# A change to a kernel

A Trainium2 kernel in raw Bass. Each change is traced through the code before it is run; then its result is given, and at the end why.

## The inputs

From the reference program:

~~~python
D_MODEL = 1024
BATCH = 1
SEQ = 512
DEPTH = 2
HEAD_DIM = 64
MIX_WIDTH = D_MODEL
A_HEADS = 4
DIFF_QK_DIM = HEAD_DIM // 2
DIFF_V_DIM = HEAD_DIM
B_HEADS = 6
C_HEADS = 6
DILATED_PATTERNS = ((128, 1), (512, 4), (2048, 16))
Q_BLOCK = 128
ROPE_THETA = 10000.0
D_FF = 2816
CONV_WIDTH = 3
NORM_EPS = 1e-6
SUBLN_EPS = 1e-5
FORGET_BIAS_INIT = 4.0
A_Q = A_HEADS * 2 * DIFF_QK_DIM
A_K = A_HEADS * 2 * DIFF_QK_DIM
A_V = A_HEADS * DIFF_V_DIM
B_W = B_HEADS * HEAD_DIM
C_W = C_HEADS * HEAD_DIM
IN_COLS = A_Q + A_K + A_V + 3 * B_W + 3 * C_W + C_HEADS
DEPTH_2 = 1
CHUNK = 64
N_MEM = 256
D_MIX = D_MODEL
D_RNN = D_MIX // 2
D_ATT = D_MIX - D_RNN
N_RNN_BLOCKS = 8
RNN_BLOCK = D_RNN // N_RNN_BLOCKS
CONV_WIDTH_2 = 4
RG_LRU_C = 8.0
N_ATT_HEADS = 8
ATT_HEAD_DIM = D_ATT // N_ATT_HEADS
LEFT_CHUNKS = 8
BAND = (LEFT_CHUNKS + 1) * CHUNK
REL_CLIP = 128
N_XHEADS = 4
XHEAD_DIM = D_MODEL // N_XHEADS
N_GROUPS = 4
EXPERTS_PER_GROUP = 8
N_EXPERTS = N_GROUPS * EXPERTS_PER_GROUP
def setup_inputs(seed=0):
    out = dict(first_inputs(seed))
    for name, value in second_inputs(seed + 1).items():
        if name != "x":
            out[name + "_2"] = value
    return out
def setup_inputs(seed=0):
    import zlib
    import numpy as np
    out = dict(_drawn_inputs(seed))
    spreads = {}
    factors = {'g_attn': 3.802,
     'subln_g': 3.404,
     'g_mlp': 3.593,
     'conv_b': 3.867,
     'rnn_ba_2': 8.0,
     'rnn_bx_2': 4.858,
     'gn_att_w_2': 3.18,
     'ln2_w_2': 8.0,
     'mem_norm_w_2': 8.0,
     'router_group_b_2': 64.0,
     'router_expert_b_2': 38.352,
     'final_norm_w_2': 7.772,
     'ln3_w_2': 8.0}
    for name, (base, spread) in spreads.items():
        noise = np.random.default_rng([zlib.crc32(name.encode()), seed]).standard_normal(out[name].shape)
        drawn = base * np.exp(spread * noise) if base else spread * noise
        out[name] = jnp.asarray(drawn.astype(out[name].dtype))
    for name, factor in factors.items():
        out[name] = (out[name] * factor).astype(out[name].dtype)
    return out
~~~

## The kernel

This version passes the check below. Parts that the changes do not touch are left out, as marked.

~~~python
import math
from contextlib import ExitStack
import numpy as np
import concourse.bass as bass
from concourse import mybir
P = 128
T = 512
NT = T // P
D = 1024
KD = D // P
DEPTH = 2
HD = 64
A_HEADS, B_HEADS, C_HEADS = 4, 6, 6
# ... lines 14 to 29 left out
GROUPS, PER_GROUP = 4, 8
EXPERTS = GROUPS * PER_GROUP
D_EXP = 512
NR = GROUPS + EXPERTS
BLK = 128
SUB = 64
OVER = 8
BLOCKS = EXPERTS + OVER
PAD_ROW = 4096
TURN = (0, 1, 2, None, 3, 4, None, 5, 6, 7)
TURNS = len(TURN)
SPARE = {q: n for n, q in enumerate(q for q in range(TURNS) if TURN[q] is None)}
# ... lines 42 to 49 left out
SLOTS2 = IN2 + OUT2 + 16
# ... lines 51 to 85 left out
K_ID, K_ON, K_OD, K_OR, K_BO, K_RA, K_RB, K_TRI = (6 * T + P * i for i in range(8))
K_SEL = K_TRI + P
K_TOK = K_SEL + C_HEADS * P
SEL_LO, SEL_TWO = 32, 64
SEL_ROWS = SEL_LO + C_HEADS
K_EI = K_TOK + NT
K_BB = K_EI + EXPERTS
K_BASE = K_BB + OVER
# ... lines 94 to 98 left out
AX = mybir.AxisListType
# ... lines 100 to 127 left out
def build(nc, a):
    with ExitStack() as ctx:
# ... lines 130 to 136 left out
        hT, arena, S, tmp, kc = [sb(n, shape) for n, shape in shared.items()]
# ... lines 138 to 152 left out
        ident, ones, onesD = kc[:, K_ID:K_ID + P], kc[:, K_ON:K_ON + P], kc[:, K_OD:K_OD + P]
        onesR, blk64 = kc[:, K_OR:K_OR + P], kc[:, K_BO:K_BO + P]
        toep = sb("toep", [P, 2, T])
        sq = tmp[:, 0:2 * T].rearrange("p (b t) -> p b t", b=2)
        hn = tmp[:, 2 * T:4 * T].rearrange("p (b t) -> p b t", b=2)
        raw, t1 = sq, hn
# ... lines 159 to 164 left out
        std = sb("std", [P, T])
        rs = sb("rs", [P, T])
# ... lines 167 to 185 left out
        rt = sb("rt", [P, 6, NT, EXPERTS])
# ... lines 187 to 189 left out
        rsm = sb("rsm", [P, 12, NT])
        e32 = sb("e32", [P, 6, EXPERTS])
        i32 = sb("i32", [P, 2, EXPERTS], I32)
        slot_i = sb("slot_i", [P, 2, 2, NT], I32)
        slot_f = sb("slot_f", [P, 2, 2, NT])
        token = sb("token", [P, 2, NT])
        src_c = sb("src_c", [P, BLOCKS], I32)
        src_y = sb("src_y", [P, BLOCKS], I32)
        blkE = sb("blkE", [P, OVER], I32)
        blkU = sb("blkU", [P, OVER], I32)
        blkM = sb("blkM", [P, EXPERTS], I32)
        psum = ctx.enter_context(nc.psum_tensor("bank", [P, 8, 512], F32))
        bank = [psum[:, i, :] for i in range(8)]
# ... lines 203 to 215 left out
        xv = big[:, 12 * T:16 * T].rearrange("p (m c) -> p m c", m=2)
        o2 = v[:, :, T:2 * T]
        a_rec, g_rec = o2, qk[:, 4:8, :]
# ... lines 219 to 225 stand in the diff
              gpad[:, :, :].rearrange("p a t -> p (a t)")[:, 0:D], wgate[:, :, :, :].rearrange("p m c n -> p (m c n)")]
        XS = len(xs)
        xsT = xT[:, 4:8, :].rearrange("p (b k) (j c) -> p b (k j) c", b=2, c=P)
# ... lines 229 to 233 left out
        zero_rows = arena[:, 24576:24576 + D]
        last_is = toep[:, 0, :].rearrange("p (t c) -> p t c", t=NT)
        last_part = toep[:, 1, :].rearrange("p (t c) -> p t c", t=NT)
        last_of = toep[:, 1, :]
        last_bank = ((4, 6, 0, 2), (5, 7, 1, 3))
        last_x = [psum[:, last_bank[0][t]:last_bank[1][t] + 1, :].rearrange("p b c -> p (b c)") for t in range(2)]
        token_std, token_scale = small[:, 40:44], small[:, 44:48]
        y_got_t = ering[:, 3:5, :].rearrange("p r (i c) -> p (r i) c", c=D)
        fw = kc[:, 0:D]
# ... lines 243 to 249 stand in the diff
            mem_turned mem_ready conv2_ready gate_in gate_done gates_ready rec_in rec_a rec_t rec_u rec_s rec_g rec_ready router_in
            logits_out h_tok_ready h_tok_out x_tok_turned x_tok_ready logits_done group_shifted second_shifted
            sel_exp sel_ready count_done slots_in rows_found src_made
            plan_ready xe_in0 xe_in1 xe_in2 xe_in3 xe_in4 xe_turned xeT_ready w_e0 w_e1 w_e2 w_e3 w_e4 w_e5 w_o0 w_o1 w_o2
# ... lines 254 to 285 left out
        def slot_read(eng, l, i):
            if HALVES[i]:
                eng.wait_ge(s["tiles_done"], tiles(l, CUM[i + 1]))
# ... lines 289 to 307 left out
        def tiles(l, n):
            return l * TILES + TILES + n
        block = ctx.enter_context(nc.Block())
        @block.sync
        def _(sp):
# ... lines 313 to 341 left out
                    sp.wait_ge(s["tiles_done"], base(TILES, CUM[j + 1]))
# ... lines 343 to 392 left out
                        sp.wait_ge(s["tiles_done"], tiles(l, 2))
# ... lines 394 to 416 left out
            sp.wait_ge(s["setup_ready"], 1)
# ... lines 418 to 424 left out
            sp.wait_ge(s["tiles_done"], tiles(DEPTH - 1, CUM[SLOTS - DOWN_SLOTS]))
            sp.dma_start(mem_tok, a["mem_2"].rearrange("b (m p) d -> p (b m) d", p=P)).then_inc(s["mem_in"], 16)
            i = 0
            for name, n in (("w_in_2", IN2), ("xk_w_2", 4), ("w_out_2", OUT2), ("xv_w_2", 4), ("xq_w_2", 4), ("xo_w_2", 4)):
                w = a[name][0].rearrange("(k p) n -> p k n", p=P)
                for c in range(n):
                    if i < PROJ_RING:
                        slot_free(DEPTH, i)
                    else:
                        sp.wait_ge(s["tiles_done"], tiles(DEPTH, 2 * (i - PROJ_RING) + 2))
# ... lines 435 to 437 left out
            def load_part(e, slot, m, told):
                w = ew[m][bass.ds(e, 1)].rearrange("e (p k) n -> p (e k) n", k=KD if m < 2 else 4)
                dst = ering[:, 3 * (1 - slot) + m, :].rearrange("p (k n) -> p k n", k=w.shape[1])
                sp.dma_start(dst, w).then_inc(s[told], 16)
            def load_turn(g, q, parts):
# ... lines 443 to 452 left out
                else:
                    e, slot = g * 8 + TURN[q], TURN[q] % 2
                    was = q - 1
                    while TURN[was] is None or TURN[was] % 2 != slot:
                        if TURN[was] is None and TURN[was - 1] % 2 == slot:
                            break
                        was -= 1
                    for m in parts:
                        for half in range(2):
                            sp.wait_ge(s[f"in{half}_done" if m < 2 else f"down{half}_done"], g * TURNS + (was + 1))
                        load_part(e, slot, m, f"w_e{3 * slot + m}")
# ... lines 464 to 474 stand in the diff
                    load_turn(g, q - 1, (2,))
            for q in range(3, TURNS - 1):
                load_turn(BLOCKS // TURNS - 1, q, (0, 1))
# ... lines 478 to 489 left out
        def _(pe):
            mm = nc.tensor.matmul
            pe.sem_inc(s["tiles_done"], TILES)
# ... lines 493 to 499 left out
            for k in range(KD):
                b = bank[4 + k % 2]
                if k >= 2:
                    pe.wait_ge(s["x_updated"], k - 1)
                for t in range(NT):
                    ins = nc.tensor.transpose(b[:, t * P:(t + 1) * P], x_rows[:, t, k * P:(k + 1) * P], ident)
                ins.then_inc(s["x_turned"], 1)
            def keep_busy(b, n, width=T):
                for _ in range(n):
                    mm(b[:, 0:width], onesD, one6[:, 0:width], start=True, stop=True)
# ... lines 510 to 513 left out
            def mod_fold(done, sums, b):
# ... lines 515 to 517 left out
                ins.then_inc(s["mod_turned"], 1)
# ... lines 519 to 524 left out
            def norm_chunk(n, k, b=7):
                pe.wait_ge(s["sq_ready"], n * KD + k + 1)
                mm(bank[b][:, :], onesD, sq[:, k % 2, :], start=k == 0, stop=k == KD - 1).then_inc(s["sq_used"], 1)
            def norm_summed(n):
                pe.wait_ge(s["sq_used"], n * KD + SUMMED)
# ... lines 530 to 559 left out
                            ins.then_inc(s["tiles_done"], 1)
# ... lines 561 to 705 left out
                            half(bank[h % 2], i, j, normed_lo, lambda: [early(l, n) for n in early_slots(h, 0)]).then_inc(s["tiles_done"], 1)
# ... lines 707 to 750 left out
                    ins.then_inc(s["tiles_done"], 1)
# ... lines 752 to 756 left out
                    proj_half(bank[d % 2], i, j, normed_lo).then_inc(s["tiles_done"], 1)
# ... lines 758 to 783 left out
                                ins.then_inc(s["tiles_done"], 1)
# ... lines 785 to 800 left out
                                ins.then_inc(s["tiles_done"], 1)
# ... lines 802 to 830 left out
                    half(bank[h % 2], i, j, normed_lo).then_inc(s["tiles_done"], 1)
# ... lines 832 to 867 left out
                mem_feature(bank[h % 2], XK_AT + h // 2, h % 2).then_inc(s["tiles_done"], 1)
# ... lines 869 to 887 left out
                        proj_half(bank[d % 2], i, j, lo).then_inc(s["tiles_done"], 1)
# ... lines 889 to 896 left out
            def arrived(k):
                pe.wait_ge(s["h_ready"], 5 * KD + (k + 1))
# ... lines 899 to 902 left out
            pe.wait_ge(s["x_updated"], 72)
            for h in range(8):
# ... lines 905 to 908 left out
                mem_token(bank[h % 2], XV_AT + h // 2, h % 2).then_inc(s["tiles_done"], 1)
            i = XQ_AT
            for h in range(8):
# ... lines 912 to 914 left out
                if h == 0:
                    def arrived(k):
                        pe.wait_ge(s["h_ready"], 6 * KD + (k + 1))
                        pe.wait_ge(s["h_lo_ready"], 6 * KD + (k + 1))
                    proj_pair(i, normed_lo, arrived)
                elif h >= 2:
                    proj_half(bank[h % 2], i + h // 2, h % 2, normed_lo).then_inc(s["tiles_done"], 1)
# ... lines 922 to 956 left out
            for t in range(NT):
                ins = nc.tensor.transpose(bank[6][:, t * P:(t + 1) * P], rs[:, t * P:(t + 1) * P], ident)
            ins.then_inc(s["logits_done"], 1)
            keep_busy(bank[1], 7)
            pe.wait_ge(s["sel_ready"], 1)
            for t in range(NT - 1):
# ... lines 963 to 976 stand in the diff
            def turn_rows(i, n, b0=4):
                pe.wait_ge(s[f"xe_in{i}"], n * 16 + 16)
                for k in range(KD):
# ... lines 980 to 1008 left out
            def expert_in(g, q, first=False):
                g, q = g + q // TURNS, q % TURNS
                b, par = g * TURNS + q, q % 2
                if TURN[q] is None:
                    o, slot = g * len(SPARE) + SPARE[q], TURN[q - 1] % 2
# ... lines 1014 to 1028 left out
                else:
                    e, slot = g * 8 + TURN[q], TURN[q] % 2
# ... lines 1031 to 1034 left out
                    for m in range(2):
                        pe.wait_ge(s[f"w_e{3 * slot + m}"], g * 64 + (16 * (TURN[q] // 2) + 16))
                    gate_up(par, slot, 0)
                    second_half(more, gate_up, par, slot, "in1_done")
            def expert_out(g, q, first=False):
                g, q = g + q // TURNS, q % TURNS
                b, par = g * TURNS + q, q % 2
                if TURN[q] is None:
                    o, slot = g * len(SPARE) + SPARE[q], TURN[q - 1] % 2
# ... lines 1044 to 1056 left out
                else:
                    e, slot = g * 8 + TURN[q], TURN[q] % 2
# ... lines 1059 to 1063 left out
                    pe.wait_ge(s[f"w_e{3 * slot + 2}"], g * 64 + (16 * (TURN[q] // 2) + 16))
                    down(par, slot, 0)
                    second_half(more, down, par, slot, "down1_done")
            def expert_turn(g, q, first=False, last=False):
# ... lines 1068 to 1078 left out
                if TURN[(q + 1) % TURNS] is not None:
                    turn_rows((q + 1) % XS, g * (TURNS // XS) + (q + 1) // XS)
                expert_out(g, q - 1, first)
            turn_rows(0, 0)
# ... lines 1083 to 1091 stand in the diff
                    expert_turn(g, q)
            for q in range(2, TURNS):
# ... lines 1094 to 1100 stand in the diff
            def last_rows(t, c):
                for half in range(2):
                    pe.wait_ge(s[f"y{half}_ready"], 2 * (BLOCKS - 1) + c + 1)
                mm(bank[last_bank[c][t]][:, :], last_of[:, t * P:(t + 1) * P], ysb[:, 1, c * T:(c + 1) * T], start=t >= 2, stop=True).then_inc(s["tiles_done"], 1)
# ... lines 1105 to 1114 left out
        def _(act):
            af = nc.scalar.activation
            act.wait_ge(s["setup_ready"], 1)
# ... lines 1118 to 1120 left out
            def norm_sum(n, before, b=7, also=None):
                for k in range(KD):
                    if also is not None:
                        also(k)
                    act.wait_ge(s["x_updated"], before + (k + 1))
                    if k >= 2:
                        act.wait_ge(s["sq_used"], n * KD + (k - 1))
                    af(sq[:, k % 2, :], xT[:, k, :], ACT.Square).then_inc(s["sq_ready"], 1)
                act.wait_ge(s["sq_used"], n * KD + KD)
                af(std[:, :], bank[b][:, :], ACT.Sqrt, bias=epsc[:, 0:1]).then_inc(s["std_ready"], 1)
            def norm_shift(n, shift):
                for k in range(KD):
                    act.wait_ge(s["hn_ready"], n * KD + (k + 1))
                    af(hT_r[:, k, :], hn[:, k % 2, :], ACT.Identity, bias=pc[:, shift + k:shift + k + 1]).then_inc(s["h_ready"], 1)
            def norm_hi(k, hn0):
                act.wait_ge(s["hn_ready"], hn0 + (k + 1))
                af(hT_r[:, k, :], hn[:, k % 2, :], ACT.Copy).then_inc(s["h_ready"], 1)
            def attention(jobs, U, N, J, out, after=None, tail=None):
# ... lines 1139 to 1141 left out
                for j in range(n + LAG + 1):
# ... lines 1143 to 1150 left out
                    if LAG <= j < n + LAG:
                        jj = j - LAG
                        w = (jobs[jj][3] + 1) * P
                        for tile in range(tile0[jj], tile0[jj + 1]):
# ... lines 1155 to 1157 left out
                            af(turned(tile)[:, 0:w], bank[4 + tile % 2][:, 0:w], ACT.Copy).then_inc(s["pt_ready"], 1)
                    if j >= LAG + 2 and last_of_pair(jobs[j - LAG - 2]):
                        pair = jobs[j - LAG - 2][2] // 2
                        act.wait_ge(s["pv_done"], J + (j - LAG - 1))
                        af(out(pair), bank[6 + pair % 2][:, :], ACT.Copy).then_inc(s["o_copied"], 1)
# ... lines 1163 to 1166 left out
                af(out(pair), bank[6 + pair % 2][:, :], ACT.Copy).then_inc(s["o_copied"], 1)
# ... lines 1168 to 1192 left out
                    act.wait_ge(s["tiles_done"], tiles(l, CUM[j + 1]))
                elif HALVES[j]:
                    act.wait_ge(s["tiles_done"], l * TILES + CUM[j + 1])
# ... lines 1196 to 1202 left out
                    act.wait_ge(s["tiles_done"], tiles(DEPTH, 2 * (i - 1)))
                elif HALVES[SLOTS - 2 + i]:
                    act.wait_ge(s["tiles_done"], DEPTH * TILES + CUM[SLOTS - 1 + i])
# ... lines 1206 to 1239 left out
                    act.wait_ge(s["tiles_done"], tiles(l, h + 1))
# ... lines 1241 to 1292 left out
                    act.wait_ge(s["tiles_done"], l * TILES + (TILES + CUM[IN_SLOTS + OUT_SLOTS + n] + 2))
# ... lines 1294 to 1331 left out
            for h in range(2 * IN2):
                if h >= 16:
                    act.wait_ge(s["tiles_done"], tiles(L, h + 1))
# ... lines 1335 to 1337 left out
                    c, t0 = (h - h % 2 - 16) * P, 2 * (h % 2)
# ... lines 1339 to 1384 left out
                act.wait_ge(s["tiles_done"], tiles(L, 2 * XK_AT + h + 1))
# ... lines 1386 to 1415 left out
                act.wait_ge(s["tiles_done"], tiles(L, 2 * XV_AT + h + 1))
# ... lines 1417 to 1423 left out
                act.wait_ge(s["tiles_done"], tiles(L, 2 * XQ_AT + h + 1))
# ... lines 1425 to 1429 left out
            for j in range(n + 4):
# ... lines 1431 to 1436 left out
                if 2 <= j < n + 2:
# ... lines 1438 to 1442 left out
                    af(PTx[:, g % 2, 0:2, qb * P:(qb + 1) * P], bank[4 + jj % 2][:, 0:2 * P].rearrange("p (k q) -> p k q", q=P), ACT.Copy).then_inc(s["pt_ready"], 1)
                if j >= 4 and (j - 4) % NT == NT - 1:
                    g = (j - 4) // NT
                    act.wait_ge(s["pv_done"], G + g + 1)
                    for dt in range(2):
                        af(hT_r[:, 2 * g + dt, :], bank[6 + dt][:, :], ACT.Copy).then_inc(s["o_copied"], 1)
            def x_tok_copy(k):
                act.wait_ge(s["x_tok_turned"], k + 1)
                for pair in range(2):
                    af(xtok_pairs[pair][:, :, k * P:(k + 1) * P], bank[2 + k % 2][:, 2 * pair * P:2 * (pair + 1) * P].rearrange("p (t c) -> p t c", t=2),
                       ACT.Copy).then_inc(s["x_tok_ready"], 1)
            for k in range(KD):
# ... lines 1455 to 1458 left out
                act.wait_ge(s["x_updated"], 72 + k + 1)
                if k >= 2:
                    act.wait_ge(s["sq_used"], 8 * KD + (k - 1))
                af(sq[:, k % 2, :], xT[:, k, :], ACT.Square).then_inc(s["sq_ready"], 1)
# ... lines 1463 to 1465 left out
            af(rs[SUB:P, :], bank[7][SUB:P, :], ACT.Copy).then_inc(s["logits_out"], 1)
            act.wait_ge(s["logits_done"], 2)
            af(token_std, bank[6][:, SUB:SUB + 3 * P + 1:P], ACT.Sqrt, bias=epsc[:, 0:1]).then_inc(s["std_ready"], 1)
            x_tok_copy(KD - 1)
            act.wait_ge(s["x_tok_ready"], 2 * KD)
            act.wait_ge(s["rs_ready"], DEPTH + 3)
            for t in range(NT):
                af(x_rows[:, t, :], xtok[t], ACT.Copy, scale=token_scale[:, t:t + 1]).then_inc(s["h_tok_ready"], 1)
                act.wait_ge(s["h_tok_ready"], t + 1)
                act.dma_start(h_dram[t * P:(t + 1) * P, :], x_rows[:, t, :]).then_inc(s["h_tok_out"], 16)
# ... lines 1476 to 1478 left out
            af(rsm[:, 4, :], rsm[:, 4, :], ACT.Exp).then_inc(s["sel_exp"], 1)
            act.dma_start(fw, bass.AP(a["final_norm_w_2"].tensor, 0, [[0, P], [1, D]])).then_inc(s["fw_in"], 16)
            def expert_silu(b, first=False):
                for half, gate0 in enumerate((SUB, 0)):
# ... lines 1483 to 1485 left out
                    af(eg[half * SUB:(half + 1) * SUB, :], bank[half][gate0:gate0 + SUB, :], ACT.Silu).then_inc(s["silu_e"], 1)
            def copy_act(b):
                act.wait_ge(s["actT_turned"], b + 1)
                af(eaT, bank[6][:, :].rearrange("p (k c) -> p k c", k=4), ACT.Copy).then_inc(s["actT_ready"], 1)
            def copy_out(b, par, sent):
                if sent is not None:
                    act.wait_ge(s[f"y_out{par}"], sent)
                act.wait_ge(s["down0_done"], b + 1)
                for c in range(2):
# ... lines 1495 to 1502 stand in the diff
            expert_silu(2)
            copy_act(1)
            copy_out(1, 1, None)
# ... lines 1506 to 1516 left out
            for c in range(2):
                for half in range(2):
                    act.wait_ge(s[f"down{half}_done"], BLOCKS)
                    af(ysb[half * SUB:(half + 1) * SUB, 1, c * T:(c + 1) * T], bank[2 + half][c * SUB:(c + 1) * SUB, :], ACT.Copy).then_inc(s[f"y{half}_ready"], 1)
            af(small[:, 36:37], epsc[:, 0:1], ACT.Sqrt)
            for t in range(NT):
                if t < 2:
                    act.wait_ge(s["tiles_done"], tiles(DEPTH, 2 * SLOTS2) + 2 * t + 2)
# ... lines 1525 to 1530 left out
        def _(dve):
            vec = nc.vector
            base = [0, 0]
            def link(ins):
                base[1] += 1
                ins.then_inc(s["chain"], 1)
                dve.wait_ge(s["chain"], base[0] + base[1])
            def stt(out, in0, sc, in1, op0, op1):
                return vec.scalar_tensor_tensor(out=out, in0=in0, scalar=sc, in1=in1, op0=op0, op1=op1)
            def log_sigmoid_terms(z, e, t, out, announce, wait_exp):
                stt(e, z, -1.0, z, ALU.mult, ALU.max).then_inc(announce, 1)
# ... lines 1542 to 1565 left out
            vec.memset(small[:, :], 0.0).then_inc(s["setup_ready"], 1)
            dve.wait_ge(s["setup_ready"], 1)
# ... lines 1568 to 1575 left out
            vec.tensor_scalar(pc2[:, E_ROOT:E_ROOT + KD], pc2[:, E_ROOT:E_ROOT + KD], EPS2, None, ALU.add).then_inc(s["fin_gain"], 1)
# ... lines 1577 to 1579 left out
                vec.tensor_copy(xT[:, k, :], bank[4 + k % 2][:, :]).then_inc(s["x_updated"], 1)
# ... lines 1581 to 1604 left out
                    vec.tensor_tensor(rs[:, :], sq[:, 0, :], sq[:, 1, :], ALU.add).then_inc(s["sq_used"], 2)
                elif k > 1:
                    dve.wait_ge(s["sq_used"], n * KD + k)
                    vec.tensor_tensor(rs[:, :], rs[:, :], sq[:, k % 2, :], ALU.add).then_inc(s["sq_used"], 1)
# ... lines 1609 to 1752 left out
            with dve.Fori(0, DEPTH) as l:
                base[0], base[1] = l * CH_LAYER + CH0, 0
                with dve.If(l > 0):
                    proj_rest(l, 0)
                    dve.wait_ge(s["x_updated"], l * 24 + KD)
                    vec.tensor_copy(pc[:, :].rearrange("p (o c) -> p o c", o=1), pcall[:, bass.ds(l, 1), :])
                    dve.wait_ge(s["std_ready"], 2 * l + 1)
                    vec.reciprocal(rs[:, :], std[:, :]).then_inc(s["rs_ready"], 1)
                dve.wait_ge(s["rs_ready"], l + 1)
# ... lines 1762 to 1765 left out
                vec.tensor_tensor(wfz_r[:, 1, :, :], wfz[:, :, :], wfz_r[:, 0, :, :], ALU.subtract).then_inc(s["fz_lo"], 1)
# ... lines 1767 to 1769 left out
                for h in range(2 * IN_SLOTS):
                    if h in ROPE:
# ... lines 1772 to 1784 left out
                        vec.tensor_tensor(qk[:, QK_OF[h], :], t1[:, r % 2, :], rot[:, r % 2, :], ALU.add).then_inc(s["rope_done"], 1)
# ... lines 1786 to 1799 left out
                for t in range(2):
                    dve.wait_ge(s["sub_root"], l * 2 + (t + 1))
                    stt(sub_dev(t), hT[:, t, :], pc[:, C_SUB:C_SUB + 1], sub_dev(t), ALU.mult, ALU.mult).then_inc(s["sub_done"], 1)
                for t in range(2):
                    dve.wait_ge(s["sub_hi"], l * 2 + (t + 1))
                    vec.tensor_tensor(h_lo[:, t, :], sub_dev(t), hT_r[:, t, :], ALU.subtract).then_inc(s["sub_lo"], 1)
                proj_rest(l, IN_SLOTS + 1)
                for d in range(KD):
                    dve.wait_ge(s["tiles_done"], tiles(l, CUM[IN_SLOTS] + d + 1))
# ... lines 1809 to 1813 left out
                    if d == 6:
                        split_lo(l, 0)
                norm(2 * l + 1, C_GM, pc, SH2)
# ... lines 1817 to 1823 stand in the diff
                    hh, f = divmod(n, UP_SLOTS + DOWN_SLOTS)
                    if f < UP_SLOTS:
                        f += hh * FH
# ... lines 1827 to 1832 left out
                        stt(y[:, f % 2, :], gpad[:, f % 2, 0:T], col(0), y[:, f % 2, :], ALU.mult, ALU.add).then_inc(s["conv_done"], 1)
# ... lines 1834 to 1852 left out
            for k in range(KD):
                dve.wait_ge(s["h_ready"], 4 * KD + (k + 1))
                if k == KD // 2:
                    dve.wait_ge(s["mem_turned"], KD)
                stt(h_lo[:, k, :], xT[:, k, :], pc2[:, E_LN1 + k:E_LN1 + k + 1], hT_r[:, k, :], ALU.mult, ALU.subtract).then_inc(s["h_lo_ready"], 1)
# ... lines 1858 to 1861 left out
            dve.wait_ge(s["std_ready"], 2 * L + 1)
            vec.reciprocal(late_scale, std[:, :]).then_inc(s["rs_ready"], 1)
            dve.wait_ge(s["rs_ready"], DEPTH + 1)
            def take(h):
                dve.wait_ge(s["tiles_done"], tiles(L, h + 1))
# ... lines 1867 to 1884 left out
            def rec_root(c):
# ... lines 1886 to 1888 left out
                stt(r_gate[c], h_rec[c % 2], 2.0, r_gate[c], ALU.mult, ALU.mult).then_inc(s["rec_u"], 1)
# ... lines 1890 to 1902 left out
                    vec.tensor_tensor(total, parts[0] if k == 1 else total, parts[k], ALU.add).then_inc(s["sq_used"], 1)
# ... lines 1904 to 1911 left out
            vec.tensor_copy(token_rs, bank[6][:, 0:3 * P + 1:P]).then_inc(s["rs_ready"], 1)
# ... lines 1913 to 1967 left out
            def group_scaled(grp):
                src, g = ((xc, E_GR), (o2, E_GA))[grp]
                for k in range(CT):
                    stt(S[:, k, :], src[:, k, :], pc2[:, g + k:g + k + 1], rs[:, :], ALU.mult, ALU.mult).then_inc(s["g_ready"], 1)
            def group_rest(grp):
                for k in range(CT):
                    at = CT * grp + k
                    dve.wait_ge(s["h_ready"], 5 * KD + (at + 1))
                    vec.tensor_tensor(h_lo[:, at, :], S[:, k, :], hT_r[:, at, :], ALU.subtract).then_inc(s["h_lo_ready"], 1)
            dve.wait_ge(s["std_ready"], 7)
# ... lines 1978 to 1984 left out
            dve.wait_ge(s["std_ready"], 8)
# ... lines 1986 to 1992 left out
            def to_x(i, beside=None):
                for d in range(KD):
                    dve.wait_ge(s["tiles_done"], tiles(L, 2 * i + d + 1))
# ... lines 1996 to 2008 left out
            dve.wait_ge(s["x_updated"], 64)
# ... lines 2010 to 2035 left out
            dve.wait_ge(s["router_in"], 48)
            vec.memset(wrt_pad[:, KD * NR:(KD - 1) * NR + SUB], 0.0)
# ... lines 2038 to 2043 stand in the diff
            dve.wait_ge(s["std_ready"], 10)
            vec.reciprocal(token_scale, token_std).then_inc(s["rs_ready"], 1)
            dve.wait_ge(s["rs_ready"], DEPTH + 3)
            tt = vec.tensor_tensor
            for t in range(NT):
                ins = stt(rlog[:, t, :], bank[6][:, t * P:t * P + NR], token_scale[:, t:t + 1], rb[:, :], ALU.mult, ALU.add)
# ... lines 2050 to 2060 left out
            tt(rg4[:, 0, :, :], glog, rsm[:, 0, :].unsqueeze(2).to_broadcast([P, NT, GROUPS]), ALU.subtract).then_inc(s["group_shifted"], 1)
            link(vec.tensor_scalar(rg4[:, 2, :, :], rg4[:, 2, :, :], 1.0, -NEG, ALU.subtract, ALU.mult))
            el = rt[:, 0, :, :]
            for t in range(NT):
                ins = tt(el[:, t, :].rearrange("p (g e) -> p g e", g=GROUPS), rlog[:, t, GROUPS:NR].rearrange("p (g e) -> p g e", g=GROUPS),
                         rg4[:, 2, t, :].unsqueeze(2).to_broadcast([P, GROUPS, PER_GROUP]), ALU.add)
            link(ins)
            first_max(el, EXPERTS, rsm[:, 1, :], rt[:, 1, :, :], rt[:, 2, :, :])
            link(stt(el, rt[:, 2, :, :], 3.0 * NEG, el, ALU.mult, ALU.add))
# ... lines 2070 to 2080 stand in the diff
            link(vec.tensor_scalar(i32[:, 1, :], i32[:, 0, :], shift, shift, ALU.arith_shift_right, ALU.logical_shift_left))
            link(vec.tensor_copy(e32[:, 1, :], i32[:, 1, :]))
            link(vec.tensor_tensor_scan(e32[:, 2, :], one6[:, 0:EXPERTS], e32[:, 1, :], 0.0, ALU.mult, ALU.add))
            base_of = kc[:, K_BASE:K_BASE + EXPERTS]
# ... lines 2085 to 2126 stand in the diff
                    for half in range(2):
                        dve.wait_ge(s[f"in{half}_done"], b - 1)
                for k in (0, 4):
                    gain = gcol[:, k:k + 4].unsqueeze(2).to_broadcast([P, 4, P])
                    ins = tt(xsT[:, par, k:k + 4, :], bank[b0 + k // 4][:, :].rearrange("p (k c) -> p k c", k=4), gain, ALU.mult)
                ins.then_inc(s["xeT_ready"], 1)
            def expert_act(b, first=False):
                if not first:
                    dve.wait_ge(s["actT_turned"], b)
                for half in range(2):
                    at = slice(half * SUB, (half + 1) * SUB)
                    dve.wait_ge(s["silu_e"], b * 2 + (half + 1))
                    tt(ea[at, :], eg[at, :], bank[half][at, :], ALU.mult).then_inc(s["act_e"], 1)
            def expert_copy(b, par, sent):
                if sent is not None:
                    dve.wait_ge(s[f"y_out{par}"], sent)
                dve.wait_ge(s["down1_done"], b + 1)
                for c in range(2):
# ... lines 2145 to 2150 stand in the diff
            link(vec.tensor_scalar(rsm[:, 6, :], rsm[:, 4, :], 1.0, None, ALU.add))
            link(tt(rsm[:, 6, :], rsm[:, 6, :], rsm[:, 5, :], ALU.mult))
            link(vec.reciprocal(rsm[:, 7, :], rsm[:, 6, :]))
            link(tt(rsm[:, 8, :], rsm[:, 7, :], rsm[:, 4, :], ALU.mult))
            link(vec.tensor_scalar(slot_f[:, 0, :, :], slot, -float(BLK * COLUMN[BLOCKS - 1]), None, ALU.add))
            for j, part in enumerate((last_is, last_part)):
                for t in range(NT):
                    ins = vec.tensor_scalar(part[:, t, :], row_ids, slot_f[:, 0, j, t:t + 1], rsm[:, 7 + j, t:t + 1], ALU.is_equal, ALU.mult)
# ... lines 2159 to 2164 stand in the diff
            expert_act(2)
            expert_rows(3, 1)
            expert_copy(1, 1, None)
# ... lines 2168 to 2184 left out
            def last_add(t):
                for c in range(2):
                    dve.wait_ge(s["tiles_done"], tiles(DEPTH, 2 * SLOTS2) + 2 * t + c + 1)
                    ins = tt(xtok[t][:, c * T:(c + 1) * T], xtok[t][:, c * T:(c + 1) * T], bank[last_bank[c][t]][:, :], ALU.add)
                ins.then_inc(s["y_used"], 1)
            def scaled(t):
                dve.wait_ge(s["fin_std"], t + 1)
                link(vec.reciprocal(small[:, 36 + t:37 + t], small[:, 36 + t:37 + t]))
                stt(xtok[t], last_x[t] if t < 2 else xtok[t], small[:, 36 + t:37 + t], fw, ALU.mult, ALU.mult).then_inc(s["out_ready"], 1)
# ... lines 2194 to 2200 left out
        def _(pool):
            pool.wait_ge(s["plan_ready"], 1)
            pool.wait_ge(s["h_tok_out"], 16 * NT)
            pool.wait_ge(s["x_tok_turned"], KD)
            def take_rows(b):
                if b >= XS:
                    pool.wait_ge(s["xe_turned"], b - XS + 1)
                pool.indirect_dma_start(xs[b % XS], None, h_dram, bass.IndirectOffsetOnAxis(src_c[:, COLUMN[b]:COLUMN[b] + 1], 0),
                                        bounds_check=T - 1, oob_is_err=False).then_inc(s[f"xe_in{b % XS}"], 16)
            def give_rows(b):
                for half in range(2):
# ... lines 2212 to 2222 stand in the diff
                give_rows(b)
def constants():
    k = np.zeros((P, NK), np.float32)
    p, pos = np.arange(P), np.arange(T, dtype=np.float32)
    for at_c, at_s, at_r, dim in ((K_CA, K_SA, K_RA, HD // 2), (K_CB, K_SB, K_RB, HD)):
        inv = (1.0 / (np.float32(10000.0) ** (np.arange(0, dim, 2, dtype=np.float32) / np.float32(dim)))).astype(np.float32)
        ang = inv[(p % dim) % (dim // 2)][:, None] * pos[None, :]
# ... lines 2230 to 2287 left out
~~~

## The check

Each version is built for the chip and then run in the instruction-level simulator with its race detector on. The run must end, and the outputs must be finite and agree with the reference within bounds. A version can fail by a data race, a semaphore race, a deadlock, NaN or inf, wrong values, a read of memory that it has not written, or a refusal by the build. The simulator fills memory that was never written with NaN and refuses most reads of bytes that still belong to an earlier tile.

## Change 1, to the kernel above

~~~diff
--- before.py
+++ after.py
@@ -219,7 +219,12 @@
         squares = [sq[:, 0, :], sq[:, 1, :], rot[:, 0, :], rot[:, 1, :]]
         o_lo = [kc_r[:, d * T:(d + 1) * T] if d < 6 else arena_r[:, 22528 + d * T:22528 + (d + 1) * T] for d in range(KD)]
         row_is = wgate[:, :, :, :]
-        block_is = toep[:, 1, 0:2 * NT * BLOCKS].rearrange("p (j t b) -> p j t b", j=2, t=NT)
+        place_of = toep[:, 1, :].rearrange("p (j t b) -> p j t b", j=2, t=NT)
+        row_spare = sq[:, :, :].rearrange("p j (t c) -> p j t c", t=NT)
+        spare_is = std[:, 64:128].rearrange("p (j t b) -> p j t b", j=2, t=NT)
+        place_spare = std[:, 256:384].rearrange("p (j t b) -> p j t b", j=2, t=NT)
+        rank_of = std[:, 400:408].rearrange("p (j t) -> p j t", j=2)
+        pad_cols = std[:, 416:480]
         row_ids, block_ids = kc[:, K_RA:K_RA + P], kc[:, K_RB:K_RB + BLOCKS]
         ering = arena[:, 0:24576].rearrange("p (r c) -> p r c", r=6)
         xs = [xT[:, 0:2, :].rearrange("p k t -> p (k t)"), xT[:, 2:4, :].rearrange("p k t -> p (k t)"), kc[:, D:2 * D],
@@ -243,7 +248,7 @@
         names = """consts_in tables_in mod_copied x_in rows_in small_in w6_in mod_in0 mod_in1 mod_in2 mod_in3 mod_in4 mod_in5 mod_in6 mod_in7
             mod_rest0 mod_rest1
             w_in0 w_in1 w_in2 w_in3 w_in4 rows_turned cols_copied silu_c lam_exp lam2 sub_root mod_used
-            next_added mod_turned x_turned x_updated setup_ready rs_ready fin_gain fin_root sq_ready sq_used std_ready hn_ready h_ready
+            last_turned mod_turned x_turned x_updated setup_ready rs_ready fin_gain fin_root sq_ready sq_used std_ready hn_ready h_ready
             tiles_done down_done acc_copied rot_done rope_done fz_done z_ready z_abs z_exp decay_ready chain s_done
             max_ready exp_done p_ready t_done pt_ready pv_done o_copied sub_sq sub_sum sub_std sub_done
             hi_ready lo_ready h_lo_ready o_low sub_hi sub_lo fz_hi fz_lo g_ready gated_hi gated_lo_ready gpad_ready conv_done silu_done act_ready toep_in0 toep_in1 toep_in2 toep_in3 mem_in mem_sq mem_std mem_scaled
@@ -464,11 +469,14 @@
             sp.wait_ge(s["o_copied"], DEPTH * PAIRS + HEADS2 // 2 + 2 * XHEADS)
             for m in range(3):
                 load_part(0, 0, m, f"w_e{m}")
+            sp.wait_ge(s["tiles_done"], tiles(DEPTH, 2 * (SLOTS2 - 1)))
+            load_part(1, 1, 0, "w_e3")
             sp.wait_ge(s["tiles_done"], tiles(DEPTH, 2 * SLOTS2))
-            for m in range(3):
+            sp.wait_ge(s["h_tok_out"], 16 * NT)
+            for m in (1, 2):
                 load_part(1, 1, m, f"w_e{3 + m}")
-            sp.wait_ge(s["plan_ready"], 2)
             load_turn(0, 2, (0, 1))
+            sp.wait_ge(s["plan_ready"], 3)
             for g in range(BLOCKS // TURNS - 1):
                 for q in range(3, TURNS + 3):
                     load_turn(g, q, (0, 1))
@@ -963,14 +971,15 @@
                 mm(bank[4][:, (t + 1) * EXPERTS:NT * EXPERTS].rearrange("p (t e) -> p t e", e=EXPERTS), ones,
                    rt[:, 5, t, :].unsqueeze(1).to_broadcast([P, NT - 1 - t, EXPERTS]), start=t == 0, stop=False)
             for t0, t1 in ((1, NT), (0, 1)):
-                mm(bank[4][:, t0 * EXPERTS:t1 * EXPERTS].rearrange("p (t e) -> p t e", t=t1 - t0), kc[:, K_TRI:K_TRI + P], rt[:, 5, t0:t1, :], start=t0 == 0, stop=True)
-            ins = mm(bank[5][:, 0:NT * EXPERTS], ones, rt[:, 5, :, :].rearrange("p t e -> p (t e)"), start=True, stop=True)
+                ins = mm(bank[4][:, t0 * EXPERTS:t1 * EXPERTS].rearrange("p (t e) -> p t e", t=t1 - t0), kc[:, K_TRI:K_TRI + P], rt[:, 5, t0:t1, :], start=t0 == 0, stop=True)
             ins.then_inc(s["count_done"], 1)
-            keep_busy(bank[1], 7)
+            mm(bank[5][:, 0:NT * EXPERTS], ones, rt[:, 5, :, :].rearrange("p t e -> p (t e)"), start=True, stop=True).then_inc(s["count_done"], 1)
+            mm(bank[6][:, 0:SUB], ones, pad_cols, start=True, stop=False)
+            keep_busy(bank[1], 1)
             for j in range(2):
                 pe.wait_ge(s["rows_found"], j + 1)
                 for t in range(NT):
-                    ins = mm(bank[6][:, 0:BLOCKS], row_is[:, j, t, :], block_is[:, j, t, :], start=j == 0 and t == 0, stop=j == 1 and t == NT - 1)
+                    ins = mm(bank[6][:, 0:SUB], row_is[:, j, t, :], place_of[:, j, t, :], start=False, stop=j == 1 and t == NT - 1)
             ins.then_inc(s["src_made"], 1)
             keep_busy(bank[1], 6)
             pe.wait_ge(s["plan_ready"], 2)
@@ -1083,9 +1092,16 @@
             turn_rows(1, 0, 2)
             expert_in(0, 0, True)
             pe.wait_ge(s["rows_found"], 3)
+            mm(bank[6][:, 0:2 * OVER], ones, pad_cols[:, 0:2 * OVER], start=True, stop=False)
+            for j in range(2):
+                for t in range(NT):
+                    ins = mm(bank[6][:, 0:2 * OVER], row_spare[:, j, t, :], place_spare[:, j, t, :], start=False, stop=j == 1 and t == NT - 1)
+            ins.then_inc(s["src_made"], 1)
+            pe.wait_ge(s["rows_found"], 4)
             for t in range(NT):
                 ins = nc.tensor.transpose(bank[7][:, t * P:(t + 1) * P], last_is[:, t, :], ident)
             ins.then_inc(s["src_made"], 1)
+            pe.wait_ge(s["plan_ready"], 3)
             expert_turn(0, 1, True)
             for g in range(BLOCKS // TURNS - 1):
                 for q in range(2, TURNS + 2):
@@ -1094,7 +1110,7 @@
                 expert_turn(BLOCKS // TURNS - 1, q, last=q == TURNS - 1)
             turn_act(BLOCKS - 1)
             expert_out(BLOCKS // TURNS - 1, TURNS - 1)
-            pe.wait_ge(s["plan_ready"], 3)
+            pe.wait_ge(s["last_turned"], 1)
             def own_rows(t, c):
                 pe.wait_ge(s["y_added"], t + 1)
                 mm(bank[last_bank[c][t]][:, :], ident, xtok[t][:, c * T:(c + 1) * T], start=True, stop=False)
@@ -1495,8 +1511,8 @@
                     af(ysb[0:SUB, par, c * T:(c + 1) * T], bank[2][c * SUB:(c + 1) * SUB, :], ACT.Copy).then_inc(s["y0_ready"], 1)
             act.wait_ge(s["h_tok_out"], 16 * NT)
             expert_silu(0, True)
-            act.wait_ge(s["src_made"], 2)
-            af(last_of, bank[7][:, :], ACT.Copy).then_inc(s["plan_ready"], 1)
+            act.wait_ge(s["src_made"], 3)
+            af(last_of, bank[7][:, :], ACT.Copy).then_inc(s["last_turned"], 1)
             expert_silu(1)
             copy_act(0)
             copy_out(0, 0, None)
@@ -1817,7 +1833,7 @@
                 with dve.If(l < DEPTH - 1):
                     dve.wait_ge(s["mod_turned"], (l + 1) * MOD_BLOCKS + 1)
                     nxt = pcall[:, bass.ds(next_layer(l), 1), SH1:GT1]
-                    vec.tensor_tensor(nxt, nxt, bank[6][:, 0:2 * KD].rearrange("p (o c) -> p o c", o=1), ALU.add).then_inc(s["next_added"], 1)
+                    vec.tensor_tensor(nxt, nxt, bank[6][:, 0:2 * KD].rearrange("p (o c) -> p o c", o=1), ALU.add)
                 for n in range(MLP_SLOTS):
                     if n + 1 < MLP_SLOTS:
                         split_lo(l, n + 1)
@@ -2038,6 +2054,10 @@
             for k in range(KD):
                 ins = vec.tensor_scalar(wrt[:, k, :], wrt[:, k, :], pc2[:, E_LN3 + k:E_LN3 + k + 1], None, ALU.mult)
             ins.then_inc(s["fin_gain"], 1)
+            vec.memset(zero_rows, 0.0)
+            vec.memset(pad_cols, float(PAD_ROW) / P)
+            for j in range(2):
+                vec.tensor_scalar(token[:, j, :], kc[:, K_TOK:K_TOK + NT], float(j * T - PAD_ROW), None, ALU.add)
             to_x(XO_AT)
             dve.wait_ge(s["logits_done"], 1)
             vec.tensor_copy(rs[0:NR, :], bank[7][0:NR, :]).then_inc(s["logits_out"], 1)
@@ -2070,11 +2090,25 @@
             first_max(el, EXPERTS, rsm[:, 2, :], rt[:, 1, :, :], rt[:, 3, :, :])
             tt(rt[:, 5, :, :], rt[:, 2, :, :], rt[:, 3, :, :], ALU.add).then_inc(s["sel_ready"], 1)
             tt(rsm[:, 4, :], rsm[:, 2, :], rsm[:, 1, :], ALU.subtract).then_inc(s["second_shifted"], 1)
-            vec.memset(zero_rows, 0.0)
+            picked, wide = rt[:, 2:4, :, :], [P, 2, NT, EXPERTS]
+            tt(place_of[:, :, :, 0:EXPERTS], picked, token[:, 0:1, :].unsqueeze(3).to_broadcast(wide), ALU.mult)
+            link(tt(place_of[:, :, :, EXPERTS:SUB], picked, token[:, :, :].unsqueeze(3).to_broadcast(wide), ALU.mult))
+            rank = bank[4][:, 0:NT * EXPERTS].rearrange("p (t e) -> p t e", t=NT)
+            dve.wait_ge(s["count_done"], 1)
+            link(tt(rt[:, 0:2, :, :], picked, rank.unsqueeze(1).to_broadcast(wide), ALU.mult))
+            link(vec.tensor_reduce(rank_of, rt[:, 0:2, :, :], AX.X, ALU.add))
+            dve.wait_ge(s["slots_in"], 16)
             for j in range(2):
-                vec.tensor_scalar(token[:, j, :], kc[:, K_TOK:K_TOK + NT], float(j * T - PAD_ROW), None, ALU.add)
-            dve.wait_ge(s["count_done"], 1)
+                tt(row_is[:, j, :, :], row_ids.unsqueeze(1).to_broadcast([P, NT, P]), rank_of[:, j, :].unsqueeze(2).to_broadcast([P, NT, P]), ALU.is_equal).then_inc(s["rows_found"], 1)
+            dve.wait_ge(s["count_done"], 2)
             link(vec.tensor_reduce(e32[:, 5, :], bank[5][:, 0:NT * EXPERTS].rearrange("p (t e) -> p e t", t=NT), AX.X, ALU.add))
+            link(vec.tensor_scalar(e32[:, 4, :], e32[:, 5, :], float(SUB), None, ALU.is_gt))
+            pos = rt[:, 4, :, :]
+            link(vec.tensor_copy(pos, rank))
+            dve.wait_ge(s["src_made"], 1)
+            vec.tensor_copy(src_c[:, 0:EXPERTS], bank[6][:, 0:EXPERTS]).then_inc(s["plan_ready"], 1)
+            vec.tensor_copy(blkM[:, :], e32[:, 4, :])
+            vec.tensor_copy(src_y[:, 0:EXPERTS], bank[6][:, EXPERTS:SUB]).then_inc(s["plan_ready"], 1)
             link(vec.tensor_scalar(e32[:, 0, :], e32[:, 5, :], -1.0, float(BLK - 1), ALU.add, ALU.max))
             link(vec.tensor_copy(i32[:, 0, :], e32[:, 0, :]))
             shift = int(math.log2(BLK))
@@ -2085,42 +2119,13 @@
             link(stt(e32[:, 3, :], e32[:, 2, :], float(BLK * (EXPERTS - 1)), e32[:, 1, :], ALU.add, ALU.subtract))
             link(tt(e32[:, 3, :], e32[:, 3, :], base_of, ALU.subtract))
             each = lambda x: x.unsqueeze(1).to_broadcast([P, NT, EXPERTS])
-            rank, pos = bank[4][:, 0:NT * EXPERTS].rearrange("p (t e) -> p t e", t=NT), rt[:, 4, :, :]
-            link(vec.tensor_scalar(rt[:, 1, :, :], rank, float(BLK), None, ALU.is_ge))
+            link(vec.tensor_scalar(rt[:, 1, :, :], pos, float(BLK), None, ALU.is_ge))
             link(tt(rt[:, 1, :, :], rt[:, 1, :, :], each(e32[:, 3, :]), ALU.mult))
-            link(tt(pos, rank, each(base_of), ALU.add))
+            link(tt(pos, pos, each(base_of), ALU.add))
             link(tt(pos, pos, rt[:, 1, :, :], ALU.add))
-            for j in range(2):
-                link(tt(rt[:, 1, :, :], rt[:, 2 + j, :, :], pos, ALU.mult))
-                link(vec.tensor_reduce(rsm[:, 10 + j, :], rt[:, 1, :, :], AX.X, ALU.add))
+            link(tt(rt[:, 0:2, :, :], picked, pos.unsqueeze(1).to_broadcast(wide), ALU.mult))
             slot = rsm[:, 10:12, :]
-            link(vec.tensor_copy(slot_i[:, 0, :, :], slot))
-            link(vec.tensor_scalar(slot_i[:, 1, :, :], slot_i[:, 0, :, :], shift, shift, ALU.arith_shift_right, ALU.logical_shift_left))
-            link(vec.tensor_copy(slot_f[:, 0, :, :], slot_i[:, 1, :, :]))
-            link(tt(slot_f[:, 1, :, :], slot, slot_f[:, 0, :, :], ALU.subtract))
-            dve.wait_ge(s["slots_in"], 16)
-            for j in range(2):
-                wide = [P, NT, BLOCKS]
-                link(tt(block_is[:, j, :, :], block_ids.unsqueeze(1).to_broadcast(wide), slot_f[:, 0, j, :].unsqueeze(2).to_broadcast(wide), ALU.is_equal))
-                link(tt(block_is[:, j, :, :], block_is[:, j, :, :], token[:, j, :].unsqueeze(2).to_broadcast(wide), ALU.mult))
-                wide = [P, NT, P]
-                tt(row_is[:, j, :, :], row_ids.unsqueeze(1).to_broadcast(wide), slot_f[:, 1, j, :].unsqueeze(2).to_broadcast(wide), ALU.is_equal).then_inc(s["rows_found"], 1)
-            dve.wait_ge(s["src_made"], 1)
-            made = bank[6][:, 0:BLOCKS]
-            link(vec.tensor_scalar(std[:, 64:64 + BLOCKS], made, float(T - PAD_ROW), float(T), ALU.is_ge, ALU.mult))
-            link(stt(rs[:, 64:64 + BLOCKS], made, float(PAD_ROW), std[:, 64:64 + BLOCKS], ALU.add, ALU.subtract))
-            vec.tensor_copy(src_c[:, :], rs[:, 64:64 + BLOCKS]).then_inc(s["plan_ready"], 1)
-            link(vec.tensor_scalar(e32[:, 4, :], e32[:, 5, :], float(SUB), None, ALU.is_gt))
-            vec.tensor_copy(blkM[:, :], e32[:, 4, :])
-            cmp = toep[:, 0, 0:OVER * EXPERTS].rearrange("p (b e) -> p b e", b=OVER)
-            link(tt(cmp, e32[:, 2, :].unsqueeze(1).to_broadcast([P, OVER, EXPERTS]), kc[:, K_BB:K_BB + OVER].unsqueeze(2).to_broadcast([P, OVER, EXPERTS]), ALU.is_le))
-            link(vec.tensor_reduce(std[:, 0:OVER], cmp, AX.X, ALU.add))
-            link(vec.tensor_scalar(rs[:, 0:OVER], std[:, 0:OVER], float(EXPERTS), None, ALU.is_lt))
-            vec.tensor_copy(blkU[:, :], rs[:, 0:OVER])
-            link(vec.tensor_scalar(std[:, 0:OVER], std[:, 0:OVER], float(EXPERTS - 1), None, ALU.min))
-            vec.tensor_copy(blkE[:, :], std[:, 0:OVER])
-            link(vec.tensor_scalar(std[:, 128:128 + BLOCKS], made, float(PAD_ROW), None, ALU.add))
-            vec.tensor_copy(src_y[:, :], std[:, 128:128 + BLOCKS]).then_inc(s["plan_ready"], 1)
+            link(vec.tensor_reduce(slot, rt[:, 0:2, :, :], AX.X, ALU.add))
             def expert_rows(b, par, first=False, b0=4):
                 dve.wait_ge(s["xe_turned"], b + 1)
                 if not first:
@@ -2145,6 +2150,26 @@
                     vec.tensor_copy(ysb[SUB:P, par, c * T:(c + 1) * T], bank[3][c * SUB:(c + 1) * SUB, :]).then_inc(s["y1_ready"], 1)
             expert_rows(0, 0, True)
             expert_rows(1, 1, True, 2)
+            link(vec.tensor_copy(slot_i[:, 0, :, :], slot))
+            link(vec.tensor_scalar(slot_i[:, 1, :, :], slot_i[:, 0, :, :], shift, shift, ALU.arith_shift_right, ALU.logical_shift_left))
+            link(vec.tensor_copy(slot_f[:, 0, :, :], slot_i[:, 1, :, :]))
+            link(tt(slot_f[:, 1, :, :], slot, slot_f[:, 0, :, :], ALU.subtract))
+            few = [P, 2, NT, OVER]
+            spare_ids = block_ids[:, EXPERTS:BLOCKS].unsqueeze(1).unsqueeze(1).to_broadcast(few)
+            link(tt(spare_is, spare_ids, slot_f[:, 0, :, :].unsqueeze(3).to_broadcast(few), ALU.is_equal))
+            link(tt(place_spare[:, :, :, 0:OVER], spare_is, token[:, 0:1, :].unsqueeze(3).to_broadcast(few), ALU.mult))
+            link(tt(place_spare[:, :, :, OVER:2 * OVER], spare_is, token[:, :, :].unsqueeze(3).to_broadcast(few), ALU.mult))
+            for j in range(2):
+                ins = tt(row_spare[:, j, :, :], row_ids.unsqueeze(1).to_broadcast([P, NT, P]), slot_f[:, 1, j, :].unsqueeze(2).to_broadcast([P, NT, P]), ALU.is_equal)
+            ins.then_inc(s["rows_found"], 1)
+            dve.wait_ge(s["rows_found"], 3)
+            cmp = toep[:, 0, 0:OVER * EXPERTS].rearrange("p (b e) -> p b e", b=OVER)
+            link(tt(cmp, e32[:, 2, :].unsqueeze(1).to_broadcast([P, OVER, EXPERTS]), kc[:, K_BB:K_BB + OVER].unsqueeze(2).to_broadcast([P, OVER, EXPERTS]), ALU.is_le))
+            link(vec.tensor_reduce(std[:, 0:OVER], cmp, AX.X, ALU.add))
+            link(vec.tensor_scalar(rs[:, 0:OVER], std[:, 0:OVER], float(EXPERTS), None, ALU.is_lt))
+            vec.tensor_copy(blkU[:, :], rs[:, 0:OVER])
+            link(vec.tensor_scalar(std[:, 0:OVER], std[:, 0:OVER], float(EXPERTS - 1), None, ALU.min))
+            link(vec.tensor_copy(blkE[:, :], std[:, 0:OVER]))
             dve.wait_ge(s["sel_exp"], 1)
             link(vec.tensor_reduce(rsm[:, 5, :], rg4[:, 0, :, :], AX.X, ALU.add))
             dve.wait_ge(s["sel_exp"], 2)
@@ -2159,6 +2184,9 @@
             link(ins)
             tt(last_is, last_is, last_part, ALU.add).then_inc(s["rows_found"], 1)
             expert_act(0, True)
+            dve.wait_ge(s["src_made"], 2)
+            vec.tensor_copy(src_c[:, EXPERTS:BLOCKS], bank[6][:, 0:OVER])
+            vec.tensor_copy(src_y[:, EXPERTS:BLOCKS], bank[6][:, OVER:2 * OVER]).then_inc(s["plan_ready"], 1)
             expert_act(1)
             expert_rows(2, 0)
             expert_copy(0, 0, None)
@@ -2212,11 +2240,15 @@
                     pool.wait_ge(s[f"y{half}_ready"], 2 * b + 2)
                 pool.indirect_dma_start(ys_dram, bass.IndirectOffsetOnAxis(src_y[:, COLUMN[b]:COLUMN[b] + 1], 0), ysb[:, b % 2, :], None,
                                         bounds_check=2 * T - 1, oob_is_err=False).then_inc(s[f"y_out{b % 2}"], 16)
-            for b in range(XS):
+            first_spare = next(iter(SPARE))
+            for b in range(first_spare):
                 take_rows(b)
             pool.wait_ge(s["plan_ready"], 2)
             pool.indirect_dma_start(ys_dram, bass.IndirectOffsetOnAxis(src_y[:, COLUMN[BLOCKS - 1]:COLUMN[BLOCKS - 1] + 1], 0), zero_rows, None,
                                     bounds_check=2 * T - 1, oob_is_err=False).then_inc(s["y_out1"], 16)
+            pool.wait_ge(s["plan_ready"], 3)
+            for b in range(first_spare, XS):
+                take_rows(b)
             for b in range(BLOCKS - 1):
                 if b + XS < BLOCKS:
                     take_rows(b + XS)
~~~

### Trace

1. Diff in order.
 - Views: `place_of` = toep row 1 (2·4·64 = 512 columns). `row_spare` = sq. In std: `spare_is` 64:128, `place_spare` 256:384, `rank_of` 400:408, `pad_cols` 416:480.
 - Names: `next_added` becomes `last_turned`.
 - SP: one part of expert 1 loads earlier; `h_tok_out` wait added; plan wait is now 3 and later.
 - PE: `count_done` split in two; pad matmul on bank 6; a second bank 6 group for spares; new waits on `rows_found` 4 and `plan_ready` 3.
 - ACT: waits `src_made` 3, increments `last_turned`.
 - DVE: layer increment dropped; memsets and token moved up; plan rebuilt in two parts.
 - Pool: rows 0 to 2, then zero rows, then `plan_ready` 3 and the rest.

2. Semaphore producers. `plan_ready` had mixed producers, DVE twice and ACT once. Now `src_c[:, 0:EXPERTS]` gives 1, `src_y[:, 0:EXPERTS]` gives 2 and the spare `src_y` gives 3, all on DVE. `src_made` is 1, 2, 3 on PE. `rows_found` is 1, 2 (loop), 3 (`row_spare`), 4 (`last_is`) on DVE. `count_done` is 1, 2 on PE. Each has one in-order producer, so no wait is met by a different increment. PE's final wait moves to `last_turned` 1, which is ACT's increment. The dropped `next_added` has no printed waiter, and the diff removes none.

3. Does the new index arithmetic give the same table? `ones` times `pad_cols` sums 128·(4096/128) = 4096 in each of 64 columns. `token[:, 0]` is id − 4096 and `token[:, 1]` is id + 512 − 4096. Columns 0:32 of `place_of` use token 0 for both picks, giving id. Columns 32:64 use both, giving id + 512j. Empty rows stay 4096, beyond both T−1 and 2T−1. A rank of 128 or more equals no `row_ids` value, so overflow tokens leave the main columns alone.

4. Is an expert's column its own index? `COLUMN` is left out. The overflow formula is pos = rank + 128·31 + earlier overflow, so rank 128 begins at 128·32, column 32. Spares thus occupy 32 to 39 and experts 0 to 31. `load_turn` uses e = g·8+TURN[q], which fits identity columns. Nothing printed contradicts that; it remains an assumption.

5. Spares: `slot_f[:, 0]` is pos rounded down to 128, compared with `block_ids[:, 32:40]`. Non-spare tokens match nothing. Row is pos mod 128. PE starts with the pad, then adds eight matmuls into columns 0:16. DVE copies 0:8 to `src_c[:, 32:40]` and 8:16 to `src_y[:, 32:40]`. Shapes agree.

6. Bank 6 over time. Earlier readers are the `rlog` operations and `token_std`. DVE waits `std_ready` 10 before `rlog`, and `sel_ready` follows those reads; PE waits `sel_ready` before the pad matmul. First group: pad with start=True on columns 0:64, then eight with start=False on the same columns. The Trainium skill's PSUM page says `first_mm` clears the bank's bits and later matmuls add where they are set, so the sum is right. The second pad start comes after `rows_found` 3, which DVE reaches only after both reads of bank 6. `turn_act` can use bank 6 only after PE's `plan_ready` 3, which follows the spare reads. Ordered at every handover.

7. Banks 4 and 5: `turn_rows(0, 0)` overwrites them after `plan_ready` 2. Does any late code still read rank? `pos` is copied from rank and linked before the wait on `src_made` 1, and later comparisons use `pos`. `e32[:, 5]` reads bank 5 after `count_done` 2, also earlier. While DVE reads bank 4, PE writes bank 5, 6 or 1, so no same-bank pair exists.

8. DVE dependencies. `place_of` first half is unlinked but the second is linked. The rt 0:2 product is linked, `rank_of` linked, then `row_is`. `e32[:, 4]` is linked before `blkM`. `slot`, both slot_i steps, both slot_f steps, `spare_is` and `place_spare` are linked. `token` and `pad_cols` have many later links between them and any use. `el` in rt 0 is dead when overwritten; PE reads only rt 5; `picked` in rt 2:4 survives. Operands have at most three free dimensions, and at most one comes from PSUM.

9. Aliases in toep. `last_part` shares toep row 1 with `place_of`; DVE writes it after `src_made` 1, when PE's reads are done. `cmp` uses toep row 0 before `last_is`. `last_of` is written by ACT after `src_made` 3, after PE read `last_is`. `last_part` was read by DVE before `rows_found` 4. Closed.

10. sq and std. `row_spare` overwrites the last norm's squares, which PE consumed before `logits_done`. Does the token copy share sq? `x_tok_copy` is interleaved with Square writes to sq, so xtok cannot. The placement of eg, ea and eaT is left out. In std the pieces 0:8, 64:128, 256:384, 400:408 and 416:480 are disjoint. The printed late Sqrt goes to `token_std` in small, not std, so `pad_cols` is not overwritten by it. An earlier full std write is consumed by DVE before this point as far as printed.

11. Earlier memset of `zero_rows`, arena 24576:25600. `ering` ends at 24576, and `o_lo` 6 starts at 22528+3072 = 25600. The memset touches neither. Other arena users in cross-attention are left out.

12. Early load: expert 1 part 0 goes to ering row 0, arena 0:4096, when all but the last projection slot are done. Is the last slot there? 30 slots (10+4+4+4+4+4) of 2048 columns, over three positions, put slots 27 to 29 at positions 0 to 2, columns 0 to 6144. Row 0 then holds slots 27 and 28, already used. The old code loading rows 3 to 5 earlier than rows 0 to 2 fits that. `PROJ_RING` itself is not printed.

13. Pool: SPARE's first key is 3, so rows 0, 1, 2 go after `plan_ready` 1, using `src_c` columns below 32. DVE later writes 32:40, disjoint. xs[4] is wgate, holding `row_is`; it is filled only after `plan_ready` 3, while PE's read ended at `src_made` 1. Zero rows use `src_y` column 31 in the ready half. `give_rows` comes after 3.

14. Deadlock test. `plan_ready` 3 needs DVE through `expert_act(0, True)`, so silu_e 2, from ACT before its `src_made` 3 wait, from PE's `expert_in(0, 0)`, from weights loaded before SP's plan wait. It also needs `src_made` 2, which PE gives after `rows_found` 3; that DVE gives after rows 0 and 1, both taken. SP's `load_turn(0, 2)` waits `in0_done` and `in1_done` at 1, from the same `expert_in`. No cycle. `blkE` and `blkU` are complete before 3, and spare turn 3 comes after the waits for 3; `blkM` precedes 2.

15. Weighing: no printed line gives a fault. The riskiest new access is the spare group on bank 6 beside activation transposes, closed by PE's `plan_ready` 3 wait. Remaining doubt lies in unseen aliases of sq, std and the arena. The forecast is a pass.

Verdict before the run: it passes the check (chance of passing: 77 in 100).

### Result

The version passed the check. It also gave the right result on a Trainium2 chip.

## Why change 1 passed

A near version failed with a data race:

~~~text
PsumBankConflict: PSUM bank conflict (core 0): PE WRITE(bank) and the earlier DVE READ(bank) both use PSUM bank 4, partitions 0-31, and nothing orders them: the earlier instruction is DVE instruction #2051 and engine PE is only synchronized with DVE instructions through #2041.
Prior Instruction I-18514 : DVE TensorTensor wait:S[chain]>=480 out=[dt.float32@rt_set+512:[[768, 128], [1, 128]]] in=[dt.float32@bank_set+2048:[[4096, 128], [1, 128]], dt.float32@kc_set+4908:[[4940, 128], [0, 4], [1, 32]]] op=AluOpType.add  update:S[chain]++1
[cut]
~~~

From that version to this one:

~~~diff
--- before.py
+++ after.py
@@ -2104,4 +2104,6 @@
             link(vec.tensor_reduce(e32[:, 5, :], bank[5][:, 0:NT * EXPERTS].rearrange("p (t e) -> p e t", t=NT), AX.X, ALU.add))
             link(vec.tensor_scalar(e32[:, 4, :], e32[:, 5, :], float(SUB), None, ALU.is_gt))
+            pos = rt[:, 4, :, :]
+            link(vec.tensor_copy(pos, rank))
             dve.wait_ge(s["src_made"], 1)
             vec.tensor_copy(src_c[:, 0:EXPERTS], bank[6][:, 0:EXPERTS]).then_inc(s["plan_ready"], 1)
@@ -2118,8 +2120,7 @@
             link(tt(e32[:, 3, :], e32[:, 3, :], base_of, ALU.subtract))
             each = lambda x: x.unsqueeze(1).to_broadcast([P, NT, EXPERTS])
-            pos = rt[:, 4, :, :]
-            link(vec.tensor_scalar(rt[:, 1, :, :], rank, float(BLK), None, ALU.is_ge))
+            link(vec.tensor_scalar(rt[:, 1, :, :], pos, float(BLK), None, ALU.is_ge))
             link(tt(rt[:, 1, :, :], rt[:, 1, :, :], each(e32[:, 3, :]), ALU.mult))
-            link(tt(pos, rank, each(base_of), ALU.add))
+            link(tt(pos, pos, each(base_of), ALU.add))
             link(tt(pos, pos, rt[:, 1, :, :], ALU.add))
             link(tt(rt[:, 0:2, :, :], picked, pos.unsqueeze(1).to_broadcast(wide), ALU.mult))
~~~

The weakest point is PSUM bank 4. It holds the ranks, and `turn_rows(0, 0)`, with its default `b0=4`, lets PE write there once `pe.wait_ge(s["plan_ready"], 2)` is met. The change raises `plan_ready` to 2 before the overflow arithmetic, so every DVE read of the ranks must come earlier. `link(vec.tensor_copy(pos, rank))` stands before both `plan_ready` increments, and the later comparison and addition read `pos` in SBUF.

The near version kept `tt(pos, rank, each(base_of), ALU.add)` after those increments. Its message names that read: the output `rt_set+512` is `rt[:, 4]`, the input `bank_set+2048` is bank 4, and `kc_set+4908` is `K_BASE`. PE was synchronized through #2041. Counting DVE compute instructions from the `src_y` copy as #2041 puts this addition at #2051, so the covered point is likely that copy.

The rule comes from the message and the Trainium skill's PSUM page: two engines on one bank and quadrant must be ordered, reads included. By that page the overlap raises an error on the chip and can return wrong data. The near version on a chip: not run. The old kernel read `rank` before its own `plan_ready` increments, which protected it.

The trace in hindsight. The forecast was right. Step 7 decided it: it asked whether late code still reads the ranks in bank 4 after `plan_ready` 2, and closed that with the copy into `pos`, exactly the lines on which the near version differs. Steps 4 and 13 assume that `COLUMN` maps experts to their own columns. Steps 10 and 11 leave sq, std and arena users unseen, step 12's slot counts and three positions rest on constants that are not printed, and step 6 relies on an unprinted `turn_act`. The pass settles these for the tested run.

To carry over. When a change moves a semaphore increment earlier in an engine's stream, list every PSUM read on that engine that now follows it, and check which bank the waiting engine writes once released.
